# A change to a kernel

A Trainium2 kernel in Tile. Each change is traced through the code before it is run; then its result is given, and at the end why.

## The inputs

From the reference program:

~~~python
D_MODEL = 1024
BATCH = 1
SEQ = 256
DEPTH = 2
CTX_LEN = 256
GRID_W = 64
N_MIXERS = 2
N_HEADS = 16
N_KV_HEADS = 4
HEAD_DIM = D_MODEL // N_HEADS
KV_GROUP = N_HEADS // N_KV_HEADS
ROPE_PAIRS_PER_AXIS = HEAD_DIM // 4
ROPE_THETA = 10000.0
Q_BLOCK = 128
CONV_WIDTH = 31
CONV_PAD = CONV_WIDTH // 2
D_FF = (((8 * D_MODEL + 2) // 3 + 255) // 256) * 256
N_CONV_LAYERS = (DEPTH + N_MIXERS - 1) // N_MIXERS
N_ATTN_LAYERS = DEPTH // N_MIXERS
N_MOD = 6
EPS = 1e-6
HEAD_DIM_2 = 64
ROPE_DIMS = HEAD_DIM_2 // 4
ROPE_THETA_2 = 500000.0
CONV_W = 3
CONV_WIDTH_2 = 512
DIFF_HEADS = 4
DIFF_V_DIM = 2 * HEAD_DIM_2
NSA_HEADS = 8
NSA_GROUPS = 2
NSA_HPG = NSA_HEADS // NSA_GROUPS
CMP_BLOCK = 32
CMP_STRIDE = 16
SEL_BLOCK = 64
SEL_TOPK = 16
N_LOCAL_SEL = 2
WINDOW = 512
PHI_HIDDEN = 128
BRANCH_WIDTH = 512
N_BRANCHES = 3
D_FF_2 = 2816
ALPHA = (2 * DEPTH) ** 0.25
BETA = (8 * DEPTH) ** -0.25
LN_EPS = 1e-5
NEG = -1e30
BIG = 1e30
D_IN = sum(COL_SIZES)
def setup_inputs(seed=0):
    out = dict(first_inputs(seed))
    for name, value in second_inputs(seed + 1).items():
        if name != "x":
            out[name + "_2"] = value
    return out
def setup_inputs(seed=0):
    import zlib
    import numpy as np
    out = dict(_drawn_inputs(seed))
    spreads = {}
    factors = {'conv_b_pw1': 8.0,
     'conv_b_dw': 7.356,
     'conv_ln_b': 8.0,
     'conv_b_pw2': 6.771,
     'attn_q_g': 8.0,
     'attn_k_g': 8.0,
     'diff_subln_2': 8.0,
     'nsa_cmp_pos_2': 7.119,
     'ffn_conv_b_2': 6.073}
    for name, (base, spread) in spreads.items():
        noise = np.random.default_rng([zlib.crc32(name.encode()), seed]).standard_normal(out[name].shape)
        drawn = base * np.exp(spread * noise) if base else spread * noise
        out[name] = __import__('jax').numpy.asarray(drawn.astype(out[name].dtype))
    for name, factor in factors.items():
        out[name] = (out[name] * factor).astype(out[name].dtype)
    return out
~~~

## The kernel

This version passes the check below. Parts that the changes do not touch are left out, as marked.

~~~python
import math
from contextlib import ExitStack
from heapq import heappop, heappush
import numpy as np
import concourse.bass as bass
import concourse.tile as tile
from concourse import mybir
F32 = mybir.dt.float32
F32R = mybir.dt.float32r
BF16 = mybir.dt.bfloat16
I32 = mybir.dt.int32
AF = mybir.ActivationFunctionType
ALU = mybir.AluOpType
AX = mybir.AxisListType
PSUM = bass.MemoryType.PSUM
D = 1024
T = 256
# ... lines 18 to 51 left out
def plan():
# ... lines 53 to 111 left out
    for l in range(2):
# ... lines 113 to 123 left out
        vv = np.concatenate([kv(3, 0), kv(3, 1), kv(5, 0), kv(5, 1)])
# ... lines 125 to 297 left out
    def rearrange(self, pattern, **sizes):
        return self._to(lambda x: x.rearrange(pattern, **sizes), _rearrange(self.idx, pattern, sizes))
# ... lines 300 to 322 left out
        self.whole = tag.space == "psum"
# ... lines 324 to 332 left out
        self.tiles, self.next = [], 0
# ... lines 334 to 337 left out
        self.before, self.over = [], [[] for _ in range(bufs)]
# ... lines 339 to 348 left out
class Pool:
# ... lines 350 to 358 left out
    def tile(self, shape, dtype, tag=None, bufs=1, name=None):
        tag = tag or name
        if self.kind == "psum":
            width, space = 512, "psum"
        else:
            width = math.prod(shape[1:]) // (2 if dtype == BF16 else 1)
            space = "plain"
            if self.kind == "early":
                space = "early"
            elif dtype == F32R:
                space = "round" if self.kind == "all" else "late"
        g = self.tags.get(tag)
        if g is None:
            g = self.tags[tag] = Tag(self, space, width, bufs)
        assert g.space == space
        g.width = max(g.width, width)
        t = Tile(g, shape, dtype)
        g.tiles.append(t)
        return t.view()
# ... lines 378 to 384 left out
class Recorder:
# ... lines 386 to 397 left out
    def record(self, lane, name, a, k):
# ... lines 399 to 401 left out
        if name == "dma_start":
            o.eng = "SP"
            if self.queue:
                if self.queue is not True:
# ... lines 406 to 410 left out
        for x, w in o.acc:
            t, m = x.t, x.mask()
            keep = []
            for p, pm, pw in t.seen:
                if (w or pw) and pm & m and p is not o:
                    o.preds[p.i] = p
                if not (w and not (pm & ~m)) or p is o:
# ... lines 418 to 420 left out
            if not t.ops or t.ops[-1] is not o:
# ... lines 422 to 425 left out
    def cost(self, eng, name, a, k, o):
        out = a[0]
        n = math.prod(out.shape[1:]) if isinstance(out, View) else 0
        src = [x for x, w in o.acc if not w]
        ptr = sum(1 for x in src if math.prod(x.shape[1:]) == 1 and n > 1)
# ... lines 431 to 440 left out
                return c * (out.shape[0] / 128 + 0.02) if "tile_position" in k else c
            return max(107, n * 0.4167 + 3)
        if eng == "ACT":
            m = math.prod(src[0].shape[1:])
            o.act = ACT_SETS.get(a[2]) if name == "activation" else None
            nb = sum(1 for x in src[1:])
            return (50 if src[0].t.whole else 93) + 0.8333 * m + 93 * nb + (93 if "accum_out" in k else 0)
        if eng == "POOL":
# ... lines 449 to 452 left out
            if len(src) == 1:
# ... lines 454 to 456 left out
            return 69 + 6.25 * n
        if name in ("reduce_max", "reduce_sum"):
# ... lines 459 to 465 stand in the diff
        done = []
        for p in self.pools:
# ... lines 468 to 496 left out
    def place(self, space, off, width):
        if space == "psum":
            return self.banks[off // 512][:, :]
        return self.areas[space][:, off:off + width]
    def schedule(self):
# ... lines 502 to 507 left out
        for o in reversed(ops):
# ... lines 509 to 511 left out
            if o.eng == "PE":
                if nxt is not None:
# ... lines 514 to 518 left out
        for n in range(ROUNDS):
            t = self.forward()
            if best is None or t < best[0]:
# ... lines 522 to 530 left out
    def shift(self):
# ... lines 532 to 548 left out
        while left:
            best = None
            for e in ENGINES:
# ... lines 552 to 557 left out
                if best is None or t < best[0]:
# ... lines 559 to 712 left out
    def emit(self, tc, fill):
        real = lambda x: x.place() if isinstance(x, View) else x
        with ExitStack() as es:
# ... lines 716 to 718 left out
            self.banks = [b.tile([128, 512], F32, name=f"bank{i}") for i in range(self.height["psum"] // 512)]
# ... lines 720 to 723 left out
            for o in sorted(self.order, key=lambda o: (o.start, o.i)):
                while fills and fills[-1][0] <= o.start:
                    _, b, n = fills.pop()
                    for _ in range(n):
                        self.nc.tensor.matmul(self.banks[b][:, :128], *map(real, fill), start=True, stop=True)
                if early and any(x.t.tag.space == "late" for x, _ in o.acc):
# ... lines 730 to 742 left out
class Stream:
# ... lines 744 to 746 left out
    def next(self, label, t=None):
# ... lines 748 to 755 left out
        return Chunk([self.split(t[:, c:min(c + HALF, cols)]) for c in range(0, cols, HALF)])
    def split(self, src):
        n = src.shape[1]
        hi, lo = (self.pool.tile([128, HALF], F32R, tag=g, bufs=self.nsp) for g in ("hi", "lo"))
        self.nc.scalar.copy(hi[:, :n], src)
        self.nc.vector.tensor_sub(lo[:, :n], src, hi[:, :n].bitcast(F32))
        return hi, lo
class Kern:
    def __init__(self, nc, tc, I, out, dbg=None, stop=None):
        self.nc, self.tc, self.I, self.out = Recorder(nc), tc, I, out
# ... lines 766 to 778 left out
    def bank(self, tag, name=None):
# ... lines 780 to 792 left out
    def mm3(self, out, wh, wl, xh, xl, start, stop):
        mm = self.nc.tensor.matmul
        mm(out, wh, xh, start=start, stop=False)
        mm(out, wh, xl, start=False, stop=False)
        mm(out, wl, xh, start=False, stop=stop)
    def mm_late(self, terms):
        mm = self.nc.tensor.matmul
# ... lines 800 to 802 left out
        for o, wh, _, _, xl, _, last in terms:
            mm(o, wh, xl, start=False, stop=last)
    def split(self, hi, lo, src, scale=None):
        if scale is None:
            self.nc.scalar.copy(hi, src)
            self.nc.vector.tensor_sub(lo, src, hi.bitcast(F32))
# ... lines 809 to 814 stand in the diff
        return (lambda k: self.ah[:, v, k, :]), (lambda k: self.al[:, v, k, :])
    def kouter(self, label, nch, acts, banks):
        ah, al = acts
        nm = 2 * len(banks)
        last = 2 * nch - 1
        for c in range(nch):
            w = self.ws.next(label(c))
            term = lambda kk, m: (banks[m // 2][:, (m % 2) * T:(m % 2) * T + T], *w.hl((kk * nm + m) * 128, 128),
                                  ah(2 * c + kk), al(2 * c + kk), c + kk + m % 2 == 0, 2 * c + kk == last and m % 2 == 1)
            if c == nch - 1:
                for m in range(nm):
                    for kk in range(2):
                        self.mm3(*term(kk, m))
            else:
                self.mm_late([term(kk, m) for kk in range(2) for m in range(nm)])
    def pair(self, label, acts, n=T, tag="mm"):
        ah, al = acts
# ... lines 832 to 837 left out
        self.mm_late([(outs[m], *w.hl((k * 2 + m) * 128, 128), ah(k), al(k), k == 0 and (n == 512 or m == 0),
                       k == KT - 1 and (n == 512 or m == 1)) for k in range(KT) for m in range(2)])
        return outs if n == 512 else b
    def pairs_skewed(self, labels):
# ... lines 842 to 845 left out
        for v in range(2):
            ah, al = self.act(v)
            for w, o in zip(ws, outs):
                self.mm_late([(o[m][:, v * T:v * T + T], *w.hl((k * 2 + m) * 128, 128), ah(k), al(k), k == 0 and v == 0,
                               k == KT - 1 and v == 1) for k in range(KT) for m in range(2)])
        return outs
    def rsqrt(self, src, scale, eps, y=None):
        nc = self.nc
        n = src.shape[-1]
        if y is None:
            y = self.sc.tile([128, 8], F32, tag="rs", bufs=4, name="rs")[:, :n]
        nc.vector.tensor_scalar(y, src, scale, eps, op0=ALU.mult, op1=ALU.add)
# ... lines 858 to 864 left out
    def feature_means(self, tiles, tag):
        nc, banks = self.nc, []
        for k, xs in enumerate(tiles):
            n = xs[0].shape[-1]
            per = 512 // n
            for q, x in enumerate(xs):
                if q // per == len(banks):
                    banks.append(self.bank(tag, "part"))
                c, j = q % per * n, 32 * (k % 4)
                nc.tensor.matmul(banks[q // per][j:j + 32, c:c + n], self.cst("ones"), x, start=(k < 4 and c == 0),
                                 stop=(k >= 4 and (q % per == per - 1 or q == len(xs) - 1)), tile_position=(0, j))
        nq, nt = len(xs), n // 128
        parts = []
        for i, b in enumerate(banks):
            w = min(nq - i * per, per) * n
            s = (self.s512 if w > T else self.s256)("part")
            nc.scalar.copy(s[:, :w], b[:, :w])
            parts += [s[:, c:c + 128] for c in range(0, w, 128)]
        b = self.bank(tag, "means")
        for i, s in enumerate(parts):
            nc.tensor.matmul(b[:, i:i + 1], s, self.cst("mean"), start=(i == 0), stop=(i == nq * nt - 1))
# ... lines 886 to 897 left out
    def mod_steps(self, l, g, tag):
# ... lines 899 to 908 left out
        nc.scalar.copy(s, b)
# ... lines 910 to 913 left out
        for v in range(2):
            src = t.rearrange("p (i j r) -> p j i r", i=4, j=4)[:, :, :, v]
            nc.vector.tensor_add(self.mod[l][:, v, g * 16:(g + 1) * 16].rearrange("p (j i) -> p j i", j=4), src, bm)
# ... lines 917 to 935 left out
    def modulate(self, v, AB, tag, r=None):
        nc = self.nc
        if r is None:
# ... lines 939 to 941 left out
    def modulate_tile(self, v, k, AB, r):
        nc, (A, B) = self.nc, AB
        t, hi, b = self.s256("mt"), self.ah[:, v, k], B[:, v, k:k + 1]
        nc.vector.scalar_tensor_tensor(t, self.xs[:, v, k], A[:, v, k:k + 1], r, op0=ALU.mult, op1=ALU.mult)
        nc.scalar.activation(hi, t, AF.Identity, bias=b)
        nc.vector.scalar_tensor_tensor(self.al[:, v, k], t, b, hi.bitcast(F32), op0=ALU.add, op1=ALU.subtract)
# ... lines 948 to 959 left out
    def first_products(self, up, places):
# ... lines 961 to 1003 left out
        banks = [self.bank("acc", "pw1") for _ in range(4)] + [self.bank("mm", "pw1") for _ in range(2)]
# ... lines 1005 to 1026 left out
    def layer0(self):
        nc, tc, xs = self.nc, self.tc, self.xs
        with ExitStack() as es:
# ... lines 1030 to 1033 left out
            with nc.tile_pool("l0c", "early") as up:
# ... lines 1035 to 1106 left out
                for v in range(2):
                    banks = [self.bank("acc") for _ in range(4)]
# ... lines 1109 to 1116 left out
            with nc.tile_pool("l0h") as hp:
# ... lines 1118 to 1138 left out
                for n, (lo_, hi_) in enumerate(L0_PARTS):
                    while done < min(hi_ + 1, FT):
# ... lines 1141 to 1156 left out
                        place(lo_ + NS)
                    nk = hi_ - lo_
                    last = hi_ == FT
                    for v in range(2 if last else 1):
                        for c in range(2):
                            w_ = self.ws.next(("down0", n, v, c))
                            if not last:
                                for m in range(4):
                                    b = self.bank("acc")
                                    for k in range(nk):
                                        sl = (lo_ + k) % NS
                                        self.mm3(b, *w_.hl((k * 4 + m) * 128, 128), hh[:, sl, :], hl[:, sl, :],
                                                 k == 0, k == nk - 1)
                                    o = y[:, 4 * c + m].rearrange("p a b -> p (a b)")
                                    if n == 0:
                                        nc.scalar.copy(o, b)
                                    else:
                                        nc.vector.tensor_add(o, o, b)
                            else:
                                for i in range(2):
                                    b = self.bank("acc")
                                    for m in range(2):
                                        for k in range(nk):
                                            sl = (lo_ + k) % NS
                                            self.mm3(b[:, m * T:m * T + T], *w_.hl((k * 4 + 2 * i + m) * 128, 128),
# ... lines 1182 to 1198 left out
    def column_sums_(self, sums):
        nc = self.nc
        th, tl = sums
        two = lambda name: self.s512(name).rearrange("p (a b) -> p a b", a=2)
        for c in range(2):
            parts = lambda v, k: [x[:, v, 4 * k + 2 * c:4 * k + 2 * c + 2, :] for x in (self.ah, self.al)]
# ... lines 1205 to 1219 left out
            self.split(*out(0), t1)
            t2 = less1(b22, t1, "t2")
            self.split(*out(1), t2)
            self.split(*out(2), less(b22, b12, "t3"))
            self.split(*parts(1, 0), less1(b21, t2, "t4"))
    def winograd(self, label, pool, sums):
# ... lines 1226 to 1231 left out
        wa = self.ws.split(w[:, :HALF])
        nc.vector.tensor_add(s1, a21, a22)
        nc.vector.tensor_sub(s2, s1, a11)
        ws = self.ws.split(p)
        nc.vector.tensor_sub(s3, a11, a21)
        nc.vector.tensor_sub(s4, a12, s2)
        wt = self.ws.split(q)
        wb = self.ws.split(w[:, 3 * 512:])
        b = lambda v, k: [x[:, v, 4 * k:4 * k + 4, :] for x in (self.ah, self.al)]
        t = lambda i: [x[:, i] for x in sums]
        def product(bank, ws, i, xs, first=False, last=False):
            for k in range(4):
                c = 512 * i + 128 * k
                self.mm3(bank[:, :T], ws[0][:, c:c + 128], ws[1][:, c:c + 128], xs[0][:, k], xs[1][:, k],
                         first and k == 0, last and k == 3)
        w, za, zb = (self.s512(n) for n in ("w", "za", "zb"))
        x, y = slice(0, T), slice(T, 2 * T)
        two = lambda z: z.rearrange("p (a b) -> p a b", a=2)
        def products(*terms):
            bank = self.bank("mm")
            for i, (wt, c, xs) in enumerate(terms):
                for k in range(4):
                    o = 512 * c + 128 * k
                    self.mm3(bank[:, i * T:i * T + T], wt[0][:, o:o + 128], wt[1][:, o:o + 128], xs[0][:, k], xs[1][:, k],
# ... lines 1256 to 1258 left out
        nc.scalar.copy(w, o)
# ... lines 1260 to 1281 left out
    def layer1(self):
        nc, tc, xs = self.nc, self.tc, self.xs
        with ExitStack() as es:
# ... lines 1285 to 1292 stand in the diff
                b, s = self.bank("tp", "hss"), self.s512("sq")
                nc.scalar.activation(s, src, AF.Square)
                for t in range(4):
# ... lines 1296 to 1298 left out
            def normed(src, g, name):
                y = head_rms(src)
                b, ye = self.bank("tp", "hr"), self.s512("ye")
                nc.scalar.copy(ye.rearrange("p (a b) -> p a b", a=8), y[:, :, None].to_broadcast([128, 8, 64]))
# ... lines 1303 to 1306 left out
                nc.scalar.mul(q, src, g)
                nc.vector.tensor_mul(q, q, b)
                return q
            def rope(q, n2):
                t = self.s512("rp")[:, :n2 * T]
                q3, t3 = (x.rearrange("p (a b) -> p a b", a=n2) for x in (q[:, :n2 * T], t))
                nc.vector.stream_shuffle(t, q[:, :n2 * T], PAIR_AX)
                bc = lambda c: self.cst(c)[:, None, :].to_broadcast([128, n2, T])
                nc.vector.tensor_mul(t3, t3, bc("s_ax"))
                nc.gpsimd.tensor_mul(q3, q3, bc("c_ax"))
                nc.gpsimd.tensor_add(q3, q3, t3)
            qs = [self.pair(("wq", c), self.act(), tag="acc") for c in range(4)]
            ks = self.pair(("wk",), self.act(0, 512), 512)
            rq = p.tile([128, 4, 8], F32, name="rq")
            def q_part(i):
                head_rms(qs[i], rq[:, i])
                q = self.s512("qn")
# ... lines 1324 to 1334 stand in the diff
            for i in range(1, 4):
                q_part(i)
            w = self.ws.next(("wv",))
            vb = [self.bank("mm", "v") for _ in range(2)]
            for t in range(4):
                o = vb[t // 2][:, (t % 2) * T:(t % 2) * T + T]
                for k in range(KT):
# ... lines 1342 to 1359 stand in the diff
                r_ = rq[:, i // 2, c:c + 1]
                nc.vector.reduce_max(sm[:, 0:1], b, axis=AX.X, negate=True)
                nc.vector.tensor_mul(sm[:, 0:1], sm[:, 0:1], r_)
                nc.scalar.activation(E, b.rearrange("p (a b) -> p a b", a=2), AF.Exp, bias=sm[:, 0:1], scale=r_,
                                     accum_out=sm[:, 1:2])
                nc.vector.reciprocal(sm[:, 1:2], sm[:, 1:2])
                nc.vector.tensor_scalar_mul(E, E, sm[:, 1:2])
                return E
            def trans(E):
                b = self.bank("tp", "tp")
# ... lines 1370 to 1376 stand in the diff
                for k in range(4):
                    for h in range(2):
                        c = i // 4 * 128 + 64 * h
                        nc.tensor.matmul(b[64 * h:64 * h + 64, :T], vv[:, k, c:c + 64], P[:, h, k // 2, k % 2],
                                         start=(k == 0), stop=(k == 3), tile_position=(0, 64 * h))
                self.split(oh[:, i, :], ol[:, i, :], b[:, :T])
            def wo(c):
                w = self.ws.next(("wo", c))
                for kk, m in [(kk, m) for m in range(8) for kk in range(2)]:
                    k, b = 2 * c + kk, kk * 8 + m
                    self.mm3(ob[m // 2][:, (m % 2) * T:(m % 2) * T + T], *w.hl(b * 128, 128), oh[:, k, :], ol[:, k, :],
                             k == 0 and m % 2 == 0, k == 7 and m % 2 == 1)
            steps = [(i, h, qt) for i in range(8) for h in range(2) for qt in range(2)]
            pend = []
            def finish():
                E, i, h, qt = pend.pop(0)
                trans(E)
                if (h, qt) == (1, 1):
# ... lines 1395 to 1406 left out
            self.split(hx[:, 1, :, T:], lx[:, 1, :, T:], B[:, 0, :, None].to_broadcast([128, 8, 2]))
            for k in range(KT):
                x, h, a = xs[:, 0, k], self.ah[:, 1, k], A[:, 0, k:k + 1]
                nc.scalar.activation(h, x, AF.Copy, scale=a)
                nc.vector.scalar_tensor_tensor(self.al[:, 1, k], x, a, h.bitcast(F32), op0=ALU.mult, op1=ALU.subtract)
# ... lines 1412 to 1414 left out
            nc.scalar.copy(r_, r)
        with ExitStack() as es:
# ... lines 1417 to 1420 left out
            banks = [self.bank("acc", "d1") for _ in range(4)]
# ... lines 1422 to 1435 left out
            self.updown(up_, ("down", 1), banks)
            self.resid(self.halves(banks), 0, self.mod_g(1, 1), "tp", True)
            for k in range(KT):
                self.split(self.ah[:, 0, k], self.al[:, 0, k], xs[:, 0, k])
        self.dump("x3", xs[:, 0])
    def hsplit(self, p, h):
        hh = p.tile([128, T], F32R, tag="hh", bufs=8, name="hh")
        hl = p.tile([128, T], F32R, tag="hl", bufs=8, name="hl")
        self.split(hh, hl, h)
        return hh, hl
    def updown(self, up_, label, banks):
        hs = {}
        def down(c):
            w = self.ws.next(label + (c,))
            last = c == FT // 2 - 1
            if last:
                order = [(kk, m) for m in range(8) for kk in range(2)]
            else:
                order = [(kk, m) for kk in range(2) for m in range(8)]
            for kk, m in order:
                k, b = 2 * c + kk, kk * 8 + m
                self.mm3(banks[m // 2][:, (m % 2) * T:(m % 2) * T + T], *w.hl(b * 128, 128), hs[k][0], hs[k][1],
# ... lines 1458 to 1463 left out
    def ln_resid(self, banks, g, b, tag, tag2, last=False, fold=False):
        nc, xs = self.nc, self.xs
        (hx, lx), h1, l1 = self.ax, self.ah[:, 1], self.al[:, 1]
        if fold:
            for i, c in enumerate((g, b)):
                self.split(hx[:, 1, :, T + i], lx[:, 1, :, T + i], c(0, KT))
        def sums():
            for k, y in enumerate(self.halves(banks)):
# ... lines 1472 to 1474 left out
                if fold:
                    nc.scalar.activation(h1[:, k], x, AF.Copy, scale=g(k))
# ... lines 1477 to 1479 left out
        if fold:
            m = xs[:, 1, 0]
            nc.scalar.copy(m, mean)
            mean = m
        for k in range(KT):
# ... lines 1485 to 1488 left out
            if last:
                o = self.s256("fin")
                nc.scalar.activation(o, t, AF.Identity, bias=b(k), scale=g(k))
                nc.sync.dma_start(self.out[:, k, :], o)
            else:
                nc.scalar.activation(self.ah[:, 0, k], t, AF.Identity, bias=b(k), scale=g(k))
                nc.vector.tensor_scalar(x, t, g(k), b(k), op0=ALU.mult, op1=ALU.add)
                nc.vector.tensor_sub(self.al[:, 0, k], x, self.ah[:, 0, k].bitcast(F32))
# ... lines 1497 to 1509 left out
    def folded_norm(self, label, tag, mean, r):
        nc, res, s = self.nc, [], self.s512("ft")
        for m, (o, c) in enumerate(self.folded(label, tag)):
# ... lines 1513 to 1515 left out
            nc.scalar.activation(t, t, AF.Identity, bias=c[:, 1:2], scale=-1.0)
        return s
    def mixing(self, l):
        nc, tc, xs, cp = self.nc, self.tc, self.xs, self.cp
        ah, al = self.ah, self.al
        mm = nc.tensor.matmul
        act = self.act()
        two = lambda x: x.rearrange("p (a b) -> p a b", a=2)
        with ExitStack() as es:
# ... lines 1525 to 1541 stand in the diff
                nc.vector.stream_shuffle(t, src, PAIR_PT)
                bc = lambda c: self.cst(c)[:, None, :].to_broadcast([128, 2, T])
# ... lines 1544 to 1559 stand in the diff
                for kk in range(4):
                    for t in range(2):
                        k = 4 * c + kk
# ... lines 1563 to 1576 stand in the diff
            ct = cf[:, :1632].rearrange("p (a b c) -> p a b c", a=2, b=3)
            mg = xs[:, 1]
            tg = [mg, None, None]
            yah, yal = (p.tile([128, 4, T], F32R, name=n) for n in ("yah", "yal"))
            ybh, ybl = ah[:, 1, 0:4], al[:, 1, 0:4]
            ych, ycl = ah[:, 1, 4:8], al[:, 1, 4:8]
# ... lines 1583 to 1592 stand in the diff
                    nc.gpsimd.tensor_copy(ct[:, i, 2, 0:32], self.v("pos", (l * 2 + i) * 32, 32))
                b = self.pair(("kcvc", l), act)
                q, t = self.s256("kc"), self.s256("kcr")
                nc.scalar.copy(q, b[:, :T])
# ... lines 1597 to 1600 left out
                for i, x in enumerate((q, b[:, T:])):
                    for g in range(2):
                        s = x[64 * g:64 * g + 64]
                        nc.scalar.copy(ct[0:64, i, g, 0:T], s)
                        nc.vector.tensor_copy(ct[64:128, i, g, 0:T - 1], s[:, 1:])
            def f_ng():
# ... lines 1607 to 1609 left out
                self.split(wr[:, 0], wr[:, 1], wg[:, :192])
                b = self.bank("mm", "ng")
                for k in range(KT):
                    self.mm3(b[:24, :T], wr[:, 0, k * 24:k * 24 + 24], wr[:, 1, k * 24:k * 24 + 24], act[0](k), act[1](k),
                             k == 0, k == KT - 1)
                gf = self.s256("gf")
                nc.scalar.activation(gf[:24], b[:24, :T], AF.Tanh, scale=0.5)
                b = self.bank("tp", "ngt")
                for qt in range(2):
                    nc.tensor.transpose(b[:, qt * 24:qt * 24 + 24], gf[:24, qt * 128:qt * 128 + 128],
                                        self.cst("ident")[:24, :24])
                nc.vector.tensor_scalar(gts.rearrange("p a b -> p (a b)"), b[:, :48], 0.5, 0.5, op0=ALU.mult, op1=ALU.add)
            def f_phi():
# ... lines 1623 to 1636 left out
                nc.scalar.copy(s[:, :128], b[:, :128])
# ... lines 1638 to 1640 left out
                nc.vector.tensor_copy(pb, b3[:, :, 34])
                for i in range(2):
                    nc.scalar.activation(hid[:, i, :], b3[:, i, :32], AF.Gelu, bias=pb[:, i:i + 1])
# ... lines 1644 to 1652 stand in the diff
                nc.vector.tensor_copy(vc[:15], b[:15, :128])
            def f_acv(j):
                if j == 0:
# ... lines 1656 to 1658 left out
                nc.scalar.copy(s, b[:, :T])
# ... lines 1660 to 1665 left out
            def f_ab(j):
# ... lines 1667 to 1669 left out
                self.split(yah[:, 2 * j:2 * j + 2, :], yal[:, 2 * j:2 * j + 2, :], two(s))
                if j == 1:
                    self.dump(f"ya{l}", yah)
            def f_mg(i, j):
                if tg[i] is None:
                    tg[i] = big([128, 8, T], F32, f"b{i}", f"tg{i}")
                b = self.pair(("mg", l, i, j), act)
                nc.scalar.activation(tg[i][:, 2 * j:2 * j + 2, :], two(b), AF.Tanh, scale=0.5)
            def f_br(i, c, yh, yl):
                w = self.ws.next(("br", l, i, c))
                for mp in range(2):
                    b = self.bank("mm", "br")
                    for k in range(4):
                        for m in range(2):
                            self.mm3(b[:, m * T:m * T + T], *w.hl((mp * 8 + k * 2 + m) * 128, 128), yh[:, k, :], yl[:, k, :],
                                     k == 0 and m == 0, k == 3 and m == 1)
                    s = slice(4 * c + 2 * mp, 4 * c + 2 * mp + 2)
                    t, o = tg[i][:, s, :], mg[:, s, :]
                    nc.vector.scalar_tensor_tensor(t, t, 1.0, two(b), op0=ALU.add, op1=ALU.mult)
                    if i > 0:
                        nc.gpsimd.tensor_add(o, o, t)
# ... lines 1691 to 1705 stand in the diff
                        nc.vector.tensor_tensor_reduce(e, S[:, qt * T:qt * T + n], self.cst("mask")[:, T - n:], -1.0, 3e38,
                                                       ALU.add, ALU.min, sm[:, 0, c:c + 1])
                        nc.scalar.activation(e, e, AF.Exp, bias=sm[:, 0, c:c + 1], scale=-1.0,
                                             accum_out=sm[:, 1, c:c + 1])
                    Es.append(E)
                nc.vector.reciprocal(sm[:, 1, :], sm[:, 1, :])
                return Es, sm[:, 1, :]
            def trans(E):
# ... lines 1714 to 1722 stand in the diff
                    nc.vector.tensor_scalar_mul(e0, e0, r[:, qt:qt + 1])
                    nc.vector.scalar_tensor_tensor(e0, e1, r[:, 2 + qt:3 + qt], e0, op0=ALU.mult, op1=ALU.add)
                return Es[0]
            dd = xs[:, 1, 0:4]
            def diff_b(h, E):
                trans(E)
                b = self.bank("tp", "do")
                for k in range(2):
                    mm(b[:, 128 * k:T], dv[:, k, h * 128:h * 128 + 128], E[:, 256 * k:256 + 128 * k], start=(k == 0), stop=(k == 1))
                nc.scalar.copy(dd[:, h, :], b[:, :T])
            def diff_norm():
# ... lines 1734 to 1741 left out
                for i in range(2):
                    c, s = self.bank("tp", "dr"), self.s512("yb")
                    self.spread(c, y[:, 4 * i:4 * i + 4])
                    nc.vector.scalar_tensor_tensor(two(s), dd[:, 2 * i:2 * i + 2, :], self.subl[:, l:l + 1], two(c),
# ... lines 1746 to 1752 stand in the diff
                    for qt in range(2):
                        e = part(Es[h], qt)
                        nc.vector.tensor_scalar_mul(e, e, r[:, 2 * h + qt:2 * h + qt + 1])
                return Es
            def cmp_a():
                E = q_.tile([128, 2, 2, 4, 16], F32, name="Ec")
                st = q_.tile([128, 2, 2, 4], F32, name="stc")
# ... lines 1760 to 1769 stand in the diff
                    nc.vector.tensor_add(e, S5[:, :, :, h, :], bc("cmask"))
                    nc.vector.reduce_max(st[:, h], e, axis=AX.X)
                    nc.vector.tensor_sub(e, e, st[:, h][:, :, :, None].to_broadcast([128, 2, 4, 16]))
# ... lines 1773 to 1779 left out
                return E
            state = {}
            def nsa_b(i, w, Es):
# ... lines 1783 to 1785 left out
                for h in range(2):
                    trans(Es[h])
                for k in range(2):
                    for h in range(2):
                        r = slice(64 * h, 64 * h + 64)
                        mm(b[r, 128 * k:], vs[:, k, w, r], Es[h][:, 256 * k:256 + 128 * k], start=(w == 0 and k == 0), stop=False,
                           tile_position=(0, 64 * h))
                if w == 1:
                    c = self.bank("tp", "ct")
                    for h in range(2):
                        for qt in range(2):
# ... lines 1797 to 1803 stand in the diff
                if w == 1:
                    self.split(ych[:, i, :], ycl[:, i, :], b)
            fill = [lambda: f_nq(0), lambda: f_nq(1), f_kskw, f_kcvc, f_ng]
# ... lines 1807 to 1811 left out
            work = [(lambda h=h: diff_a(h), lambda E, h=h: diff_b(h, E), 1) for h in range(4)]
            for i in range(4):
                for w in range(2):
                    work.append((lambda i=i, w=w: nsa_a(i, w), lambda E, i=i, w=w: nsa_b(i, w, E), 2))
            nf, tot = len(fill), sum(x[2] for x in work)
            prev, fi, cum = None, 0, 0
            for n, (a, b, wt) in enumerate(work):
# ... lines 1819 to 1829 left out
                E = a()
# ... lines 1831 to 1833 left out
                if prev is not None:
                    prev[0](prev[1])
                prev = (b, E)
# ... lines 1837 to 1843 left out
            banks = [self.bank("acc", "w_o") for _ in range(4)]
            self.kouter(lambda c: ("w_o", l, c), 4, act, banks)
            self.stats = self.ln_resid(banks, lambda k, n=1: self.v("ln1_g", l * 8 + k, n), lambda k, n=1: self.v("ln1_b", l * 8 + k, n),
                                       "tp", "acc", fold=True)
        self.dump(f"xm{l}", xs[:, 0])
    def conv_ffn(self, l):
        nc, tc = self.nc, self.tc
        with ExitStack() as es:
# ... lines 1852 to 1855 left out
            banks = [self.bank("acc", "d2") for _ in range(4)]
            def up_(j):
                b = first[j] if j < FOLD else self.pair(("up2", l, j), self.act())
                o = self.s512("cf")
                for m in range(2):
# ... lines 1861 to 1863 left out
                    nc.scalar.activation(c, ps, AF.Identity, bias=self.v("fcb", l * 44 + f), scale=w(2))
# ... lines 1865 to 1876 left out
            self.updown(up_, ("down2", l), banks)
            self.stats = self.ln_resid(banks, lambda k, n=1: self.v("ln2_g", l * 8 + k, n),
# ... lines 1879 to 1885 left out
    def trace(self):
        nc, I = self.nc, self.I
        with ExitStack() as es:
# ... lines 1889 to 1899 left out
            self.ax = [cp.tile([128, 2, 8, T + 2], F32R, name=n) for n in ("ah", "al")]
            self.ah, self.al = (x[:, :, :, :T] for x in self.ax)
# ... lines 1902 to 1906 left out
            nc.scalar.activation(self.csil[:, :, 0:2], self.v("cc", 0, 16).rearrange("p (a b) -> p a b", a=8), AF.Silu)
# ... lines 1908 to 1913 left out
    def lam(self):
# ... lines 1915 to 1918 left out
        src = self.I["lamv"]
        nc.sync.dma_start(lv, bass.AP(tensor=src.tensor, offset=src.offset, ap=[[0, 128], [1, 512]]))
# ... lines 1921 to 1931 left out
def kernel(**inputs):
# ... lines 1933 to 1936 left out
    I = {n: nc.dram_tensor(n, a.shape, mybir.dt.from_np(a.dtype), kind="ExternalInput").ap() for n, a in arrays.items()}
# ... lines 1938 to 1943 left out
~~~

## The check

Each version is built for the chip and then run in the instruction-level simulator with its race detector on. The run must end, and the outputs must be finite and agree with the reference within bounds. A version can fail by a data race, a semaphore race, a deadlock, NaN or inf, wrong values, a read of memory that it has not written, or a refusal by the build. The simulator fills memory that was never written with NaN and refuses most reads of bytes that still belong to an earlier tile. Tile gives a tile its slot at its first write; tiles of one tag take their slots in the order in which the code first writes them, while other ready work may be reordered; a deadlock over slots is found when the kernel is built.

## Change 1, to the kernel above

~~~diff
--- before.py
+++ after.py
@@ -459,7 +459,7 @@
             return 65 + 1.0417 * math.prod(src[0].shape[1:])
         if len(src) - ptr >= 2:
             return 68 + 1.0417 * n + 61 * ptr
-        return 67 + 0.52 * n + 62 * ptr
+        return 67 + (1.0417 if any(x.t.whole for x in src) else 0.52) * n + 62 * ptr
     def lay(self):
         self.height = dict.fromkeys(SPACES, 0)
         end = self.tick()
@@ -809,6 +809,19 @@
         else:
             self.nc.scalar.mul(hi, src, scale)
             self.nc.vector.scalar_tensor_tensor(lo, src, scale, hi.bitcast(F32), op0=ALU.mult, op1=ALU.subtract)
+    def split_queries(self, q, src, scale=None):
+        for h in range(2):
+            r, o = slice(64 * h, 64 * h + 64), slice(64 - 64 * h, 128 - 64 * h)
+            self.split(q[r, h], q[o, h], src[r], scale)
+    def split_keys(self, k, kl, src):
+        for h in range(2):
+            r, o = slice(64 * h, 64 * h + 64), slice(64 - 64 * h, 128 - 64 * h)
+            self.split(k[r, h], kl[r], src[r])
+            self.nc.scalar.copy(k[o, h], src[r])
+    def mm_heads(self, out, h, q, k, kl, start, stop):
+        r = slice(64 * h, 64 * h + 64)
+        self.nc.tensor.matmul(out, q, k, start=start, stop=False)
+        self.nc.tensor.matmul(out, q[r], kl[r], start=False, stop=stop)
     def act(self, v=0, n=T):
         if n == 2 * T:
             return (lambda k: self.ah[:, :, k, :]), (lambda k: self.al[:, :, k, :])
@@ -1285,8 +1298,9 @@
             self.ps = es.enter_context(self.psum(acc=4, mm=2, tp=2))
             self.ring(es, "l1")
             p = es.enter_context(nc.tile_pool("l1"))
-            qh, ql = (p.tile([128, 8, T], F32R, name=n) for n in ("qh", "ql"))
-            kh, kl = (p.tile([128, 2, 512], F32R, name=n) for n in ("kh", "kl"))
+            qq = p.tile([128, 8, 2, T], F32R, name="qq")
+            kk = p.tile([128, 2, 2, 512], F32R, name="kk")
+            kl = p.tile([128, 2, 512], F32R, name="kl")
             vv = p.tile([128, 4, T], F32, name="vv")
             Et = p.tile([128, 2, 8, T], F32, name="Et")
             def head_rms(src, y=None):
@@ -1324,11 +1338,11 @@
                 nc.scalar.mul(q, qs[i], self.v("q_g"))
                 rope(q, 2)
                 q3 = q.rearrange("p (a b) -> p a b", a=2)
-                self.split(qh[:, 2 * i:2 * i + 2, :], ql[:, 2 * i:2 * i + 2, :], q3, 0.125)
+                self.split_queries(qq[:, 2 * i:2 * i + 2].rearrange("p i h t -> p h i t"), q3, 0.125)
             def k_part(m):
                 q = normed(ks[m], self.v("k_g"), "kn")
                 rope(q, 1)
-                self.split(kh[:, m, :], kl[:, m, :], q)
+                self.split_keys(kk[:, m], kl[:, m], q)
             q_part(0)
             k_part(0)
             k_part(1)
@@ -1342,18 +1356,16 @@
                     self.mm3(o, self.ah[:, t // 2, k, t % 2 * 128:t % 2 * 128 + 128], self.al[:, t // 2, k, t % 2 * 128:t % 2 * 128 + 128],
                              *w.hl(k * T, T), k == 0, k == KT - 1)
             for t in range(2):
-                nc.vector.tensor_copy(vv[:, 2 * t:2 * t + 2, :], vb[t].rearrange("p (a b) -> p a b", a=2))
+                nc.scalar.copy(vv[:, 2 * t:2 * t + 2, :], vb[t].rearrange("p (a b) -> p a b", a=2))
             for _ in range(L1_RAW):
                 next(self.mods)
             G, AB = self.mod_g(1, 0), self.mod_ab(1, 1)
             ob = [self.bank("acc", "o1") for _ in range(4)]
-            oh, ol = qh, ql
+            oh, ol = qq[:, :, 0], qq[:, :, 1]
             def scores(i, h, qt):
                 kvp = i // 4
                 b = self.bank("mm", "sc")
-                r = slice(64 * h, 64 * h + 64)
-                qs = slice(qt * 128, qt * 128 + 128)
-                self.mm3(b, qh[r, i, qs], ql[r, i, qs], kh[r, kvp, :], kl[r, kvp, :], True, True)
+                self.mm_heads(b, h, qq[:, i, h, qt * 128:qt * 128 + 128], kk[:, kvp, h], kl[:, kvp], True, True)
                 E = Et[:, i % 2, 4 * h + 2 * qt:4 * h + 2 * qt + 2]
                 sm = p.tile([128, 2], F32, tag="sm", bufs=6, name="sm")
                 c = 4 * (i % 2) + 2 * qt + h
@@ -1370,7 +1382,7 @@
                 for k in range(4):
                     nc.tensor.transpose(b[:, k * 128:k * 128 + 128], E[:, k // 2, k % 2 * 128:k % 2 * 128 + 128],
                                         self.cst("ident"))
-                nc.vector.tensor_copy(E, b.rearrange("p (a b) -> p a b", a=2))
+                nc.scalar.copy(E, b.rearrange("p (a b) -> p a b", a=2))
             def pv(i):
                 b = self.bank("tp", "pv")
                 P = Et[:, i % 2].rearrange("p (h t c) (d q) -> p h c d t q", h=2, t=2, d=2)
@@ -1525,17 +1537,18 @@
             self.ps = es.enter_context(self.psum(acc=4, mm=2, tp=2))
             self.ring(es, "mix")
             p = es.enter_context(nc.tile_pool("mix"))
-            nqh, nql = (p.tile([128, 4, T], F32R, name=n) for n in ("nqh", "nql"))
-            ksh, ksl = (p.tile([128, 2, T], F32R, name=n) for n in ("ksh", "ksl"))
+            dq, dk = (x[:, 1].rearrange("p (i h) t -> p i h t", i=4) for x in (ah, al))
+            nq, ks = (p.tile([128, n, 2, T], F32R, name=x) for x, n in (("nq", 4), ("ks", 2)))
+            dkl, ksl = (p.tile([128, n, T], F32R, name=x) for x, n in (("dkl", 4), ("ksl", 2)))
             dv = xs[:, 1, 4:8].rearrange("p (a b) c -> p a (b c)", a=2)
             vs = p.tile([128, 2, 2, 128], F32, name="vs")
-            kch, kcl = (p.tile([128, 32], F32R, name=n) for n in ("kch", "kcl"))
+            kc, kcl = p.tile([128, 2, 16], F32R, name="kc"), p.tile([128, 16], F32R, name="kcl")
             vc = p.tile([16, 128], F32, name="vc")
             gts = p.tile([128, 2, 24], F32, name="gts")
             z = self.s256("z")
             nc.gpsimd.memset(z, 0.0)
-            for t in (kch, kcl):
-                nc.gpsimd.tensor_copy(t, z[:, :32])
+            nc.gpsimd.tensor_copy(kc, z[:, :32].rearrange("p (a b) -> p a b", a=2))
+            nc.gpsimd.tensor_copy(kcl, z[:, :16])
             def rope(src, outs):
                 q, t = self.s512("q"), self.s512("rp")
                 nc.scalar.copy(q, src)
@@ -1544,16 +1557,22 @@
                 nc.vector.tensor_mul(two(t), two(t), bc("s_pt"))
                 nc.gpsimd.tensor_mul(two(q), two(q), bc("c_pt"))
                 outs(two(q), two(t))
-            def to_split(h, lo_, scale=None):
+            def queries(x):
                 def f(q, t):
                     nc.gpsimd.tensor_add(q, q, t)
-                    self.split(h, lo_, q, scale)
+                    self.split_queries(x.rearrange("p i h t -> p h i t"), q, 0.125)
+                return f
+            def keys(x, xl):
+                def f(q, t):
+                    nc.gpsimd.tensor_add(q, q, t)
+                    self.split_keys(x.rearrange("p i h t -> p h i t"), xl, q)
                 return f
             banks = [self.folded_norm(("dk", l), "tp", *self.stats)] if l else []
             banks += [self.bank("acc", "dkdq") for _ in range(4 - l)]
             self.kouter(lambda c: ("dkdq", l, c), 4, act, banks[l:])
             for i in (0, 2, 1, 3):
-                rope(banks[i], to_split(ah[:, 1, 2 * i:2 * i + 2], al[:, 1, 2 * i:2 * i + 2], None if i < 2 else 0.125))
+                j = slice(2 * (i % 2), 2 * (i % 2) + 2)
+                rope(banks[i], keys(dk[:, j], dkl[:, j]) if i < 2 else queries(dq[:, j]))
             bs = [self.bank("mm", "dv") for _ in range(2)]
             for c in range(2):
                 w = self.ws.next(("dv", l, c))
@@ -1563,14 +1582,14 @@
                         self.mm3(bs[t], ah[:, 0, k, t * 128:t * 128 + 128], al[:, 0, k, t * 128:t * 128 + 128],
                                  *w.hl(kk * 512, 512), k == 0, k == KT - 1)
             for t in range(2):
-                nc.vector.tensor_copy(dv[:, t, :], bs[t])
+                nc.scalar.copy(dv[:, t, :], bs[t])
             w = self.ws.next(("vv", l))
             b = self.bank("mm", "vv")
             for k in range(KT):
                 for t in range(2):
                     self.mm3(b[:, t * T:t * T + T], ah[:, 0, k, t * 128:t * 128 + 128], al[:, 0, k, t * 128:t * 128 + 128],
                              *w.hl(k * T, T), k == 0 and t == 0, k == KT - 1 and t == 1)
-            nc.vector.tensor_copy(vs, b.rearrange("p (t w d) -> p t w d", t=2, w=2))
+            nc.scalar.copy(vs, b.rearrange("p (t w d) -> p t w d", t=2, w=2))
             q_ = es.enter_context(nc.tile_pool("att"))
             big = lambda shape, dt, tag, name: q_.tile(shape, dt, tag=tag, bufs=1, name=name)
             cf = big([128, 1904], F32, "b1", "ct")
@@ -1583,10 +1602,10 @@
             ac = [None]
             def f_nq(i):
                 b = self.pair((f"nq{i}", l), act)
-                rope(b, to_split(nqh[:, 2 * i:2 * i + 2, :], nql[:, 2 * i:2 * i + 2, :], 0.125))
+                rope(b, queries(nq[:, 2 * i:2 * i + 2]))
             def f_kskw():
                 b = self.pair(("kskw", l), act)
-                rope(b, to_split(ksh, ksl))
+                rope(b, keys(ks, ksl))
             def f_kcvc():
                 nc.gpsimd.memset(cf, 0.0)
                 for i in range(2):
@@ -1644,9 +1663,7 @@
                 b = self.bank("tp", "kcb")
                 mm(b[:, :15], w2[:, 64:192], hid[:, 0, 0:15], start=True, stop=False)
                 mm(b[:, :15], w2[:, 0:128], hid[:, 0, 17:32], start=False, stop=True)
-                for g in range(2):
-                    r = slice(64 * g, 64 * g + 64)
-                    self.split(kch[r, 16 * g:16 * g + 15], kcl[r, 16 * g:16 * g + 15], b[r, :15])
+                self.split_keys(kc[:, :, :15], kcl[:, :15], b[:, :15])
                 b = self.bank("tp", "vcb")
                 for g in range(2):
                     mm(b[:15, g * 64:g * 64 + 64], hid[:, 1, g * 17:g * 17 + 15], w2[:, 192:], start=True, stop=True)
@@ -1691,15 +1708,13 @@
                     if i == 2:
                         self.split(ah[:, 0, s], al[:, 0, s], o, 0.5)
             part = lambda E, qt: E[:, 128 * qt:128 + 256 * qt]
-            def sc_exp(qh, ql, kh, kl):
+            def sc_exp(q, k, kl):
                 Es = []
                 sm = p.tile([128, 2, 4], F32, tag="sm", bufs=6, name="sm")
                 for h in range(2):
-                    r = slice(64 * h, 64 * h + 64)
                     S = self.bank("acc", "S")
                     for qt in range(2):
-                        qs = slice(qt * 128, qt * 128 + 128)
-                        self.mm3(S[:, qt * T:qt * T + T], qh[r, qs], ql[r, qs], kh[r], kl[r], qt == 0, qt == 1)
+                        self.mm_heads(S[:, qt * T:qt * T + T], h, q[:, h, qt * 128:qt * 128 + 128], k[:, h], kl, qt == 0, qt == 1)
                     E = q_.tile([128, 384], F32, tag="E", bufs=4, name="E")
                     for qt in range(2):
                         c, n, e = 2 * h + qt, 128 * (qt + 1), part(E, qt)
@@ -1714,9 +1729,9 @@
                 b = self.bank("tp", "tp")
                 for i in range(0, 384, 128):
                     nc.tensor.transpose(b[:, i:i + 128], E[:, i:i + 128], self.cst("ident"))
-                nc.vector.tensor_copy(E, b[:, :384])
+                nc.scalar.copy(E, b[:, :384])
             def diff_a(h):
-                Es, r = sc_exp(ah[:, 1, 4 + h], al[:, 1, 4 + h], ah[:, 1, h], al[:, 1, h])
+                Es, r = sc_exp(dq[:, h], dk[:, h], dkl[:, h])
                 nc.vector.tensor_scalar_mul(r[:, 2:4], r[:, 2:4], self.nlam[:, l:l + 1])
                 for qt in range(2):
                     e0, e1 = part(Es[0], qt), part(Es[1], qt)
@@ -1746,7 +1761,7 @@
                                                    op0=ALU.mult, op1=ALU.mult)
                     self.split(ybh[:, 2 * i:2 * i + 2, :], ybl[:, 2 * i:2 * i + 2, :], two(s))
             def nsa_a(i, w):
-                Es, r = sc_exp(nqh[:, i, :], nql[:, i, :], ksh[:, w, :], ksl[:, w, :])
+                Es, r = sc_exp(nq[:, i], ks[:, w], ksl[:, w])
                 for h in range(2):
                     hd = i + 4 * h
                     nc.vector.tensor_mul(r[:, 2 * h:2 * h + 2], r[:, 2 * h:2 * h + 2], gts[:, :, hd * 3 + 1 + w])
@@ -1760,10 +1775,11 @@
                 S = self.bank("acc", "cS")
                 S5 = S[:, :256].rearrange("p (a b h c) -> p a b h c", a=2, b=4, h=2)
                 for qt in range(2):
-                    qs = slice(qt * 128, qt * 128 + 128)
                     for i in range(4):
-                        o = S[:, (qt * 4 + i) * 32:(qt * 4 + i) * 32 + 32]
-                        self.mm3(o, nqh[:, i, qs], nql[:, i, qs], kch, kcl, qt == 0 and i == 0, qt == 1 and i == 3)
+                        for h in range(2):
+                            o = (qt * 8 + i * 2 + h) * 16
+                            self.mm_heads(S[:, o:o + 16], h, nq[:, i, h, qt * 128:qt * 128 + 128], kc[:, h], kcl,
+                                          qt == i == h == 0, qt == 1 and i == 3 and h == 1)
                 for h in range(2):
                     bc = lambda c: two(self.cst(c))[:, :, None, :].to_broadcast([128, 2, 4, 16])
                     e = E[:, h]
@@ -1797,7 +1813,7 @@
                             nc.tensor.transpose(c[:16, h * T + qt * 128:h * T + qt * 128 + 128], state["Ec"][:, h, qt, i, :],
                                                 self.cst("ident"))
                     cc = self.s512("cc")
-                    nc.vector.tensor_copy(cc[:16], c[:16, :])
+                    nc.scalar.copy(cc[:16], c[:16, :])
                     for h in range(2):
                         r = slice(64 * h, 64 * h + 64)
                         mm(b[r], vc[:15, r], cc[:15, h * T:h * T + T], start=False, stop=True, tile_position=(0, 64 * h))
~~~

### Trace

1. The hunks in order.
- `cost`: a single-source VectorE op with a PSUM source is priced at 1.0417 per element.
- New helpers `split_queries`, `split_keys`, `mm_heads`.
- layer1: `qq` [128,8,2,T], `kk` [128,2,2,512], `kl` replace `qh/ql/kh/kl`; `oh, ol` become `qq[:, :, 0]`, `qq[:, :, 1]`; `scores` uses `mm_heads`; two PSUM copies move to ScalarE.
- mixing: `dq`, `dk` are views of `ah[:, 1]`, `al[:, 1]`; new `nq`, `ks`, `dkl`, `ksl`, `kc`, `kcl`; closures `queries`, `keys`.
- Copies into `dv`, `vs`, `E`, `cc` move to ScalarE.
- `f_phi`, `sc_exp`, `diff_a`, `nsa_a`, `cmp_a` use the new layouts.

2. Does `mm_heads` give the three products of `mm3`? For h=0, r=0:64 and o=64:128. `split(q[r, h], q[o, h], src[r])` puts hi at rows 0:64 and lo at rows 64:128 of slot 0. `split_keys` puts k hi at rows r of slot h, again at rows o through `scalar.copy(k[o, h], src[r])`, and lo in `kl[r]`. The first matmul over 128 rows gives qh·kh + ql·kh; the second, `q[r], kl[r]`, gives qh·kl. For h=1 the halves swap and the sum is the same. All 128 rows of both slots of q and k, and both halves of `kl`, are written. The arithmetic holds.

3. Is the first matmul legal? Both operands are F32R with 128 partitions, and the outputs are 512, 256 or 16 columns within one bank. The second matmul has the K=64 form that the old `mm3` on `[r]` had.

4. Are the VectorE inputs in the splits aligned? For queries: `scalar_tensor_tensor(lo, src, scale, hi.bitcast(F32), ...)` reads `src[r]` and `q[r, h]`, which both start at partition 64h; only the output starts at 64-64h. The Trainium skill, "VectorE: DVE Perf Modes", states that the back end compares the start partitions of the SBUF inputs and refuses a mismatch. The inputs match, and the scale 0.125 is an immediate, so neither that refusal nor the quadrant hang applies. In `split_keys` the `tensor_sub` has all three operands at r. An output shifted by 64 partitions already occurs in `nc.vector.tensor_copy(ct[64:128, i, g, 0:T - 1], s[:, 1:])` with g=0 and in `nc.scalar.copy(ct[0:64, i, g, 0:T], s)` with g=1. For a two-input op with a shifted output the Trainium skill names no restriction beyond the hold; this remains the riskiest instruction.

5. Shapes. In layer1 the rearranged slice is [p,h,2,T], so `q[r, h]` is [64,2,256], matching `q3[r]`. `kk[:, m][r, h]` is [64,512], `kl[:, m][r]` is [64,512]. In mixing, `x[:, 1]` is [128,8,T] viewed as [p,4,2,T]; `dk[:, j]` rearranged and indexed gives [64,2,256], and `dkl[:, j][r]` is [64,2,256]. The step of i is 2·258 elements, inside the partition row. For `kc[:, :, :15]`, `k[r, h]` is [64,15], equal to `b[r, :15]`.

6. Index mapping for dkdq. Old: bank i went to tiles 2i, 2i+1, so banks 0,1 were key tiles 0..3 and banks 2,3 were query tiles 4..7. New: i=0 gives dk[0:2], i=2 gives dq[0:2], i=1 gives dk[2:4], i=3 gives dq[2:4]. `diff_a(h)` takes `dq[:, h], dk[:, h], dkl[:, h]`, the same pairing as tile 4+h with tile h.

7. Aliasing in `ah[:, 1]`, `al[:, 1]`. `ybh, ybl = [:, 1, 0:4]` and `ych, ycl = [:, 1, 4:8]` share these bytes. Now tiles 4,5 hold head 2 and tiles 6,7 head 3 (dq in `ah`, dk in `al`); tiles 0..3 hold heads 0,1. Is a tile overwritten before its `diff_a`? `work` lists the four diff items first. The loop runs `E = a()` and then `prev[0](prev[1])`, except at n=4: n=0..3 call `diff_a(0..3)`; n=4 calls `diff_b(3)` then `nsa_a(0,0)`; `nsa_b(0,1)` at n=6 is the first write of `ych[:, 0]`. `diff_norm` reads all four `dd` tiles, which need `diff_b(3)`, so it follows `diff_a(3)`; its call site is left out. Every read precedes the overwrite in program order, and `record` adds an edge by `if (w or pw) and pm & m`.

8. The fold at l=1. `ln_resid(fold=True)` leaves data in `ah[:, 1]`; the call before mixing at l=1 has its arguments left out. `self.folded_norm(("dk", l), ...)` is issued before any `rope`, and the whole range `[:, 1, 0:8, :T]` was overwritten by the ropes before as well. The union of written bytes is unchanged.

9. Aliasing `oh/ol` in layer1. `pv(i)` writes `qq[:, i, 0]` and `qq[:, i, 1]`, read by `scores(i, 0, ·)` and `scores(i, 1, ·)`. `finish` reaches the (1,1) branch only after all four scores of i were issued, since pv needs their E. Tile i+1 is untouched. In `wo` the local `kk` is a loop variable of that function, and `scores` sees the tile; in the `wv` loop the printed variables are `t` and `k`, and lines after 1342 show no rebinding of `kk`.

10. `cmp_a`. Old column for (qt,i,h) was (qt·4+i)·32 + 16h, from the block-diagonal `kch`. New o = (qt·8+2i+h)·16 is the same: 0, 16 first, 112 at (0,3,1), 240 last. `kc[:, h]` is [128,16]; column 15 of `kc` and `kcl` is zero from the gpsimd copies of `z`. `start` is true only at qt=i=h=0. The Trainium skill, "PSUM — Partial Sum Buffer", states that this clears the bits over the bank on the written quadrants, here all four, so each later group overwrites and then adds.

11. Row tiles in one bank. In `cmp_a` the K=64 matmul of h=0 (rows 0:64) and that of h=1 (rows 64:128) now write the same bank. The same skill page warns that different row tiles of one tiling mode writing one bank and quadrant collide. The sequence is full(h0), half(0:64), full(h1), half(64:128): a full-array matmul stands between any two half tiles, and it occupies all row groups, so two different row tiles are not adjacent. The emit order is `sorted(..., key=(o.start, o.i))` with `whole` set for PSUM, which chains writes to one bank tile in program order. In `sc_exp` and `scores` each bank has one h. A conflict is not shown, but this is a residual risk.

12. `split_keys` on PSUM `b` in `f_phi`: ScalarE reads `b[r]` twice per h and VectorE once. VectorE h=0 reads quadrants 0,1, and the second ScalarE copy reads the same quadrants. Tile serializes two engines on one bank tile, so the pair is ordered. The `tensor_sub` has one PSUM input only.

13. Copies moved to ScalarE are F32 PSUM reads into F32 SBUF, with at most three free dims for `vs`; legal. `E` is read by the transposes before the copy rewrites it, ordered through `b`.

14. Space. layer1: q is unchanged at 16 KiB; k grows from 8 to 12 KiB. mixing: nq equal at 8 KiB, ks +2 KiB, dkl +4 KiB, kcl smaller: about +6 KiB in an F32R area. The area sizes are left out, so the total cannot be formed.

15. Weighing. No printed line shows a fault. The riskiest new access is the shifted-output `scalar_tensor_tensor` in `split_queries`, closed by both inputs starting at r; next come the half tiles in bank "cS", separated by `matmul(out, q, k, ...)`, and the unseen space total. The forecast is a pass.

Verdict before the run: it passes the check (chance of passing: 69 in 100).

### Result

The version failed with a data race.

~~~text
PsumBankConflict: PSUM bank conflict (core 0): PE WRITE(bank3_66) and the earlier PE WRITE(bank3_66) both use PSUM bank 3, partitions 0-31, and nothing orders them: the earlier instruction is PE instruction #7098 and engine PE is only synchronized with PE instructions through #7078. PSUM collision: two Tensor Engine matmuls from different row tiles (stationary operands at SBUF partitions 0 and 64, tiling mode 64x128) write the same PSUM bank quadrant (partitions 0-127 and 0-127) without ordering. The PE array runs different row tiles of one tiling mode concurrently; on trn2 this is NRT error 1004 (PSUM_COLLISION) at 4 or more fp32 columns per matmul and silently wrong sums at 1-2 columns.
Prior Instruction I-9877 :  PE Matmult out=[dt.float32@bank3_66_set:[[512, 128], [1, 16]]] in=[dt.float32r@late_2303_set+4640:[[10240, 64], [1, 16]], dt.float32r@late_2303_set:[[10240, 64], [1, 128]]] start_tensor_calc=False stop_tensor_calc=False tile_size=(64, 128) tile_position=(0, 0) 
Current Instruction I-9881 :  PE Matmult out=[dt.float32@bank3_66_set+16:[[512, 128], [1, 16]]] in=[dt.float32r@late_2303_set+660000:[[10240, 64], [1, 16]], dt.float32r@late_2303_set+655616:[[10240, 64], [1, 128]]] start_tensor_calc=False stop_tensor_calc=False tile_size=(64, 128) tile_position=(64, 0) 
~~~

## Trying a fix

Step 11 met this pair but dismissed it wrongly. I-9877 writes `bank3_66` at offset 0 from tile_position (0, 0); I-9881 writes the same bank at +16 from (64, 0). With 16 columns per head, these are the `q[r], kl[r]` matmuls of `mm_heads` for h=0 and h=1 at qt=i=0 in `cmp_a`. The earlier one is PE #7098, while PE is synchronized only through #7078: for the check, the full-height matmul between them sets no order. The change's `for h in range(2)` over one "cS" bank brought in both row tiles; the old `mm3` used all 128 rows. Each head needs its own bank. `scores` and `sc_exp` already keep one h per bank. Moving the products into the reading loop needs no two banks open together and leaves `mm_heads` intact.

~~~diff
--- before.py
+++ after.py
@@ -1773,16 +1773,15 @@
                 E = q_.tile([128, 2, 2, 4, 16], F32, name="Ec")
                 st = q_.tile([128, 2, 2, 4], F32, name="stc")
-                S = self.bank("acc", "cS")
-                S5 = S[:, :256].rearrange("p (a b h c) -> p a b h c", a=2, b=4, h=2)
-                for qt in range(2):
-                    for i in range(4):
-                        for h in range(2):
-                            o = (qt * 8 + i * 2 + h) * 16
+                for h in range(2):
+                    S = self.bank("acc", "cS")
+                    S4 = S[:, :128].rearrange("p (a b c) -> p a b c", a=2, b=4)
+                    for qt in range(2):
+                        for i in range(4):
+                            o = (qt * 4 + i) * 16
                             self.mm_heads(S[:, o:o + 16], h, nq[:, i, h, qt * 128:qt * 128 + 128], kc[:, h], kcl,
-                                          qt == i == h == 0, qt == 1 and i == 3 and h == 1)
-                for h in range(2):
+                                          qt == i == 0, qt == 1 and i == 3)
                     bc = lambda c: two(self.cst(c))[:, :, None, :].to_broadcast([128, 2, 4, 16])
                     e = E[:, h]
-                    nc.vector.tensor_add(e, S5[:, :, :, h, :], bc("cmask"))
+                    nc.vector.tensor_add(e, S4, bc("cmask"))
                     nc.vector.reduce_max(st[:, h], e, axis=AX.X)
                     nc.vector.tensor_sub(e, e, st[:, h][:, :, :, None].to_broadcast([128, 2, 4, 16]))
~~~

Each "cS" bank now receives half tiles of one h only, so no two row tiles of one tiling mode share it. Columns run from 0 to 127 in order (qt, i, c), which `S4` reads back, and `start` clears each bank once. One more "acc" tile shifts later bank assignments, but each is read in its own iteration. The left-out lines after the subtraction likely use only `e`. A fault later in the run could still show; a pass is likely. Chance of passing: 85 in 100.

The patched version passed the check.

The run confirms that one "cS" bank per head ends the race and that left-out lines tolerate the new layout; the forecast guessed at those when it said they "likely use only `e`". The patched version was not run on a chip. It cures the fault: each bank holds half tiles of one row position, at the price of one more "acc" bank allocation per `cmp_a` call. `mm_heads` and the new layouts of the queries and keys stay. "Each head needs its own bank" above was too strict: a wait between the two row tiles would also order them.

## Why change 1 failed

The rule comes from the message and from the Trainium skill, "PSUM — Partial Sum Buffer": different row tiles cannot access one bank at the same time, and software must synchronize them. Queue order is not that synchronization. Before the change the block-diagonal `kch`, `kcl` kept the heads apart by zeros. By that page such writes at 4 or more columns (16 here) give error 1004 on trn2; whether the intervening full matmul prevents overlap there was not run.

The trace in hindsight. Step 11 named the exact pair and the rule and kept a "residual risk", but its "A conflict is not shown" is false. It rested on this argument: "a full-array matmul stands between any two half tiles, and it occupies all row groups, so two different row tiles are not adjacent." It took an intervening matmul and program order ("chains writes to one bank tile in program order") for synchronization. The printed code shows `S = self.bank("acc", "cS")` taken once outside the h loop, and the matmuls of both heads issued on the PE queue with no PE wait for the earlier matmul and no explicit drain between them. In `sc_exp` the bank is taken inside the h loop, which is the form that the patched version gives `cmp_a`. Step 15 repeated the error with "separated by `matmul(out, q, k, ...)`", and its sentence "No printed line shows a fault" is false for the same reason. Step 3 is right that the K=64 form is old, but only `scores` and `sc_exp` had it; in `cmp_a` the row tiles are new. The offsets of step 10 are right: (1·8+2·3+1)·16 is 240, and (0,3,1) gives 112.

To carry over. When a change brings in matmuls on part of the partitions (here K=64 at 0 and 64), list per PSUM bank and quadrant which row tiles write it. Two different row tiles of one tiling mode in one bank and quadrant need separate banks or quadrants, or a real wait or an explicit drain; PE queue order and a full matmul in between did not satisfy the check.
